# A change to a kernel

A Trainium2 kernel in Tile for eight cores. Each change is traced through the code before it is run; then its result is given, and at the end why.

## The inputs

From the reference program:

~~~python
D_MODEL = 1024
BATCH = 1
SEQ = 512
DEPTH = 2
CHUNK = 64
N_A = DEPTH - DEPTH // 2
N_B = DEPTH // 2
EPS = 1e-6
DN_HEADS = 8
DN_HEAD_DIM = 128
DN_W = DN_HEADS * DN_HEAD_DIM
DN_CONV = 4
SW_Q_HEADS = 16
SW_KV_HEADS = 2
SW_HEAD_DIM = 64
SW_W = SW_Q_HEADS * SW_HEAD_DIM
SW_KV_W = SW_KV_HEADS * SW_HEAD_DIM
WINDOW = 128
WINDOW_CHUNKS = WINDOW // CHUNK
MEM_LEN = 256
MEM_HEADS = 4
MEM_HEAD_DIM = 128
MEM_W = MEM_HEADS * MEM_HEAD_DIM
D_FF = -(-8 * D_MODEL // (3 * 256)) * 256
A_IN = 4 * DN_W + 2 * DN_HEADS + MEM_W
A_OUT = DN_W + MEM_W
B_IN = SW_W + MEM_W
B_OUT = SW_W + MEM_W
kernel_name = 'yoco_gated_deltanet_swa_sink_alibi_memory'
~~~

The reference program's inputs, by name, type and shape, before any split over the cores:

~~~text
x: bfloat16 [1, 512, 1024]
mem: bfloat16 [1, 256, 1024]
a_norm: bfloat16 [1, 1024]
a_w_in: bfloat16 [1, 1024, 4624]
a_conv: bfloat16 [1, 4, 3072]
a_A_log: bfloat16 [1, 8]
a_dt_bias: bfloat16 [1, 8]
a_out_norm: bfloat16 [1, 128]
a_w_out: bfloat16 [1, 1536, 1024]
kv_norm: bfloat16 [1024]
w_kv: bfloat16 [1024, 256]
k_norm: bfloat16 [64]
b_norm: bfloat16 [1, 1024]
b_w_in: bfloat16 [1, 1024, 1536]
b_q_norm: bfloat16 [1, 64]
b_sinks: bfloat16 [1, 16]
b_w_out: bfloat16 [1, 1536, 1024]
mem_norm: bfloat16 [2, 1024]
w_mem_kv: bfloat16 [2, 1024, 1024]
mem_q_norm: bfloat16 [2, 128]
mem_k_norm: bfloat16 [2, 128]
ffn_norm: bfloat16 [2, 1024]
w_gate_up: bfloat16 [2, 1024, 5632]
w_down: bfloat16 [2, 2816, 1024]
~~~

## The kernel

This version passes the check below. Parts that the changes do not touch are left out, as marked.

~~~python
from concourse import mybir
import concourse.bass as bass
AF = mybir.ActivationFunctionType
ALU = mybir.AluOpType
AX = mybir.AxisListType
BF = mybir.dt.bfloat16
HF = mybir.dt.float16
F32 = mybir.dt.float32
I32 = mybir.dt.int32
ENGINES = {mybir.EngineType.Activation, mybir.EngineType.SP, mybir.EngineType.PE, mybir.EngineType.DVE,
           mybir.EngineType.Pool}
GROUPS = [list(range(8))]
EPS = 1e-6
NL = "natural_log_exp_and_others"
ET_SET = "exp_and_others"
CORES = ("core_a", "core_b", "hbm")
KO = (0, 1, 4, 5, 2, 3, 6, 7)
AG2 = "R p f -> S p R f"
AG3 = "R p k f -> S p k R f"
A2A = "R p S f -> S p R f"
def input_shard_spec():
    return {
        "x": (None, CORES, None),
        "w_mem_kv": (None, None, CORES),
        "w_down": (None, CORES, None),
        "a_A_log": (None, CORES),
        "a_dt_bias": (None, CORES),
    }
def kernel(tc, ins, outs):
    nc = tc.nc
    with tc.sbuf_pool(name="sb", bufs=1) as pool, tc.psum_pool(name="pp", bufs=8) as pp:
        with tc.manual_schedule(engines=ENGINES):
            _body(tc, nc, pool, pp, ins, outs[0])
def _body(tc, nc, pool, pp, ins, out):
    V, S, PE, G, SP = nc.vector, nc.scalar, nc.tensor, nc.gpsimd, nc.sync
    count = [0]
    cur_pool = [pool]
    F5 = ("f5", 4)
    G1 = ("g1", 4)
    TAGS = {"hall": 6, "xall": ("hall", 6), "part": ("hall", 6), "rx": ("hall", 6),
            "w4": 4, "wproj": 4, "wgu": 1, "wdn": 1, "wout": 1,
            "xrow": 2, "hT": 3, "BT": 6, "X": 4, "XT": 4, "Y": 4,
            "junk": 2, "hb": 2, "ffna": 3, "ffnt": F5, "ffnu": F5,
            "bqr": F5, "bqln": F5, "kTt": F5, "qTt": F5, "vTt": F5, "zTt": F5, "kln": F5, "kr": F5, "Gm": F5,
            "dg": F5, "mj": 1,
            "lr": 2, "rz": 2, "so": 2, "ge": 1,
            "kraw": G1, "kg": G1, "ksq": G1, "db": G1, "sqk": G1, "W0": G1, "kst": G1, "ETr": G1, "vst": G1, "wn": G1, "un": G1, "R": G1,
            "mqsq": 1, "mqn": 1, "mqT": 1, "mpe": 1, "mpn": 1, "mpT": 1, "mo": 2}
    MAIN = {"hall", "xall", "part", "rx", "w4", "wproj", "wgu", "wdn", "wout", "xrow", "hT", "junk", "hb",
            "mqsq", "mqn", "mqT", "mpe", "mpn", "mpT", "mo", "mqss", "mqln", "mqrs", "mnm", "msm", "mrc", "ss", "ln", "rs"}
    def sb(shape, dt=BF, name=None, main=False):
        count[0] += 1
        kw = {}
        if name in TAGS:
            v = TAGS[name]
            kw = dict(tag=v[0], bufs=v[1]) if isinstance(v, tuple) else dict(tag=name, bufs=v)
        p = pool if main or name in MAIN else cur_pool[0]
        return p.tile(list(shape), dt, name="%s_%d" % (name or "t", count[0]), **kw)
    def mb(shape, dt=BF, name=None):
        return sb(shape, dt, name, main=True)
    class Scope:
        def __init__(self, name):
            self.cm = tc.sbuf_pool(name=name, bufs=1)
            cur_pool[0] = self.cm.__enter__()
        def close(self):
            self.cm.__exit__(None, None, None)
            cur_pool[0] = pool
    def ps(shape, dt=F32):
        return pp.tile(list(shape), dt, name="bank", tag="bank")
    def act(out_, in_, func, **kw):
        return S.activation(out_, in_, func, **kw)
    def exchange(pieces, kind, pattern, between=None):
        with tc.collective(replica_groups=GROUPS, shared_outs=[o for o, _ in pieces], sems=len(pieces)) as cc:
            incs = []
            for sem, (o, i) in zip(cc.sems, pieces):
                if callable(i):
                    i = i()
                incs.append(cc.remote_dma_broadcast_einops(o, i, remote_sem=sem, **{kind: pattern}))
            if between is not None:
                between()
            for sem, inc, (o, _) in zip(cc.sems, incs, pieces):
                cc.wait_inc(sem, inc, acquire=[o])
    def gate(dst, src):
        G.tensor_copy(dst, src)
# ... lines 85 to 87 left out
    S.dma_start(out=x0[64:128, :], in_=xin[:, 512:1024])
    vecA = sb([8, 128], BF, "vecA")
    S.dma_start(out=vecA[:], in_=ins["a_norm"][0].rearrange("(k c) -> k c", c=128))
    S.preload_act_table_set(NL)
    pid_sp = SP.partition_id()
    pid_v = V.partition_id()
    vecs = [sb([40, 128], BF, "vecB"), sb([64, 128], BF, "vecC"), sb([16, 128], BF, "vecD")]
    rows = {}
    r0 = [0, 0, 0]
    def vec(b, key, src, n, eng=SP):
        eng.dma_start(out=vecs[b][r0[b]:r0[b] + n, :], in_=src)
        rows[key] = (b, r0[b])
        r0[b] += n
# ... lines 101 to 104 left out
    SP.dma_start(out=wba[:], in_=win[:, :, 4096:4112])
    wproj = [sb([128, 8, 128], BF, "wproj") for _ in range(4)]
    wk, wq, wv, wz = wproj
    def load_proj(w, j):
        SP.dma_start(out=w[:], in_=win[:, :, bass.ds(pid_sp * 128 + j * 1024, 128)])
    mem = sb([128, 2, 1024], BF, "w4")
    SP.dma_start(out=mem[:], in_=ins["mem"][0].rearrange("(t p) d -> p t d", p=128))
    wmem = sb([128, 2, 8, 128], BF, "w4")
    for i in range(2):
        SP.dma_start(out=wmem[:, i, :, :], in_=ins["w_mem_kv"][i].rearrange("(k p) n -> p k n", p=128))
    for j in range(3):
        vec(0, "conv%d" % j, ins["a_conv"][0][:, bass.ds(pid_sp * 128 + j * 1024, 128)], 4)
    vec(0, "mk", ins["mem_k_norm"][:, :], 2)
    alog = sb([128, 2], BF, "alog")
# ... lines 119 to 125 left out
    V.tensor_tensor(out=xr[:], in0=ii[:], in1=jj[:], op=ALU.bitwise_xor)
# ... lines 127 to 129 left out
    V.tensor_tensor(out=dif[:], in0=ii[:], in1=jj[:], op=ALU.subtract)
# ... lines 131 to 133 left out
    def pool_pow(o, i, e):
        G.tensor_tensor(out=o, in0=i, in1=pows[:, e:e + 1].to_broadcast([128, i.shape[-1]]), op=ALU.pow)
# ... lines 136 to 141 left out
    pairsum = mb([128, 128], F32, "pairsum")
    V.scalar_tensor_tensor(pairsum[:], xrf[:], 64.0, ident32[:], ALU.is_equal, ALU.add)
    epst = mb([128, 1], F32, "epst")
    V.memset(epst[:], EPS)
# ... lines 146 to 150 left out
    G.memset(warmt[:], 0.0)
    def warm(n, cols=512):
        p = ps([128, 512])
        for i in range(n):
            PE.matmul(p[:, 0:cols], lhsT=warmt[:, 0:128], rhs=warmt[:, 0:cols], start=True, stop=True)
    def halves(t):
        return [t[:, 0:256], t[:, 256:512]]
    def row_norm(xs, fill=0):
        ss = sb([128, 2], F32, "ss")
        for a in range(2):
            junk = sb([128, 256], BF, "junk")
            act(junk[:], xs[a], AF.Square, accum_out=ss[:, a:a + 1])
        p = ps([128, 1])
        for a in range(2):
            PE.matmul(p[:], lhsT=pairsum[:], rhs=ss[:, a:a + 1], start=(a == 0), stop=(a == 1))
        if fill:
            warm(fill)
        ln = sb([128, 1], F32, "ln")
        act(ln[:], p[:], AF.Ln, scale=1.0 / 1024.0, bias=epst[:])
        rs = sb([128, 1], F32, "rs")
        act(rs[:], ln[:], AF.Exp, scale=-0.5)
        pts = []
        for a in range(2):
            hb = sb([128, 256], HF, "hb")
            V.tensor_scalar(hb[:], xs[a], rs[:], None, ALU.mult)
            pt = ps([128, 2, 128], HF)
            for j in range(2):
                PE.transpose(pt[:, j, :], hb[:, j * 128:(j + 1) * 128], identh[:])
            pts.append(pt)
        return pts
    def add_halves(o, p, x):
        for a in range(2):
            V.tensor_tensor(out=halves(o)[a], in0=halves(p)[a], in1=halves(x)[a], op=ALU.add)
    def kpos(k):
        return (k % 4) // 2 * 4 + k // 4 * 2 + k % 2
    def gain_out(pts, g):
        h = sb([128, 8, 64], HF, "hT")
        gv = g.rearrange("p (h a b) -> p a b h", h=2, a=2)
        for a in range(2):
            V.tensor_tensor(
                out=h[:, a * 4:(a + 1) * 4, :].rearrange("p (h b) q -> p b h q", h=2),
                in0=pts[a][:].rearrange("p b (h q) -> p b h q", h=2),
                in1=gv[:, a].unsqueeze(3).to_broadcast([128, 2, 2, 64]), op=ALU.mult)
        return h
    def gather(h, between=None):
        a = [sb([128, 4, 512], HF, "hall") for _ in range(2)]
        exchange([(a[n][:].rearrange("p k (r f) -> p k r f", r=8), h[:, n * 4:n * 4 + 4, :]) for n in range(2)],
                 "repeat", AG3, between)
        return lambda k: a[kpos(k) // 4][:, kpos(k) % 4, :]
    ones32 = mb([128, 128], F32, "ones32")
    V.memset(ones32[:], 1.0)
# ... lines 202 to 214 left out
    def level_consts(ls):
        for l in ls:
            ge = sb([128, 128], F32, "ge")
            V.tensor_scalar(ge[:], xm[:], float(2 ** l), None, ALU.is_ge)
            m = mb([128, 128], HF, "lmask")
            V.scalar_tensor_tensor(m[:], xm[:], float(2 ** (l + 1)), ge[:], ALU.is_lt, ALU.mult)
            lmask.append(m)
# ... lines 222 to 228 left out
    def load_cols(b):
        p = ps([128, r0[b]], BF)
        PE.transpose(p[:], vecs[b][0:r0[b], :], identb[0:r0[b], 0:r0[b]])
        vcs[b] = mb([128, r0[b]], F32, "vc")
        V.tensor_copy(vcs[b][:], p[:])
    def col(key, n=1, off=0):
        b, r = rows[key]
        return vcs[b][:, r + off:r + off + n]
    scope = Scope("a")
    load_cols(2)
    dconv = mb([128, 12, 128], BF, "dconv")
    xpads = []
    memT = sb([128, 8, 256], BF, "w4")
    wmg = sb([128, 2, 8, 128], HF, "w4")
    mss = sb([128, 2], F32, "mss")
    mrs = sb([128, 2], F32, "mrs")
# ... lines 245 to 266 left out
        V.tensor_tensor(out=mevb[:], in0=onesb[:].unsqueeze(1).to_broadcast([128, 2, 128]),
                        in1=mev[:].unsqueeze(2).to_broadcast([128, 2, 128]), op=ALU.mult)
# ... lines 269 to 288 left out
    def mem_keys():
        kraw, kg, ksq = pkh
        pks = ps([128, 2, 256])
        for i in range(2):
            PE.matmul(pks[:, i, :], lhsT=ones128[:], rhs=ksq[:, i, :], start=True, stop=False)
            for t in range(2):
                PE.matmul(pks[:, i, t * 128:(t + 1) * 128], lhsT=mevb[:, t, :], rhs=identb[:], start=False, stop=(t == 1))
        kln = sb([128, 2, 256], F32, "kln")
        act(kln[:], pks[:], AF.Ln)
        kr = sb([128, 2, 256], F32, "kr")
        act(kr[:], kln[:], AF.Exp, scale=-0.5)
        kr_.append(kr)
    def mem_keys2():
        kraw, kg, ksq = pkh
        pv = ps([128, 2, 2, 128], HF)
        for i in range(2):
            for t in range(2):
                PE.transpose(pv[:, i, t, :], kraw[:, i, t * 128:(t + 1) * 128], identh[:])
        for i in range(2):
            act(kg[:, i, :], kraw[:, i, :], AF.Copy, scale=col("mk", 1, i))
        G.tensor_tensor(out=kvsel[:, 0, :, :], in0=kg[:], in1=kr_[0][:], op=ALU.mult)
        return pv
    def mem_values(pv):
        for t in range(2):
            act(kvsel[:, 1, :, t * 128:(t + 1) * 128], pv[:, :, t, :], AF.Copy, scale=mrs[:, t:t + 1])
    def mem_send():
        kvmine = sb([128, 2, 256], HF, "kvmine")
        V.tensor_copy(kvmine[:].unsqueeze(1), kvsel[:, bass.ds(pid_v // 4, 1), :, :])
        exchange([(mkv[:].rearrange("p r i c -> p r (i c)"), kvmine[:].rearrange("p i c -> p (i c)"))], "repeat", AG2,
                 lambda: load_rest(kvmine[0:1, 0, 0:1]))
    pkh, kr_ = [], []
    hall = gather(h0, during_gather)
# ... lines 321 to 339 left out
    for e in range(2):
        SP.dma_start(out=sinkb[e * 64:(e + 1) * 64, :], in_=ins["b_sinks"][:, e * 8:(e + 1) * 8].to_broadcast([64, 8]))
    def load_ffn(i, after=None):
        w = sb([128, 2, 8, 352], BF, "wgu")
        if after is not None:
            gate(w[0:1, 0, 0, 0:1], after)
        src = ins["w_gate_up"][i].rearrange("(k p) n -> p k n", p=128)
        for g in range(2):
            SP.dma_start(out=w[:, g, :, :], in_=src[:, :, bass.ds(pid_sp * 352 + g * 2816, 352)])
        d = sb([128, 3, 1024], BF, "wdn")
        if after is None:
            load_down(i, d)
        return w, d
    def load_down(i, d):
        SP.dma_start(out=d[:, 0:2, :], in_=ins["w_down"][i][0:256, :].rearrange("(k p) n -> p k n", p=128))
        SP.dma_start(out=d[0:96, 2, :], in_=ins["w_down"][i][256:352, :])
    wout, ffnw, wqb = [], [], []
    wkv = mb([128, 8, 256], BF, "wkv")
    winb = ins["b_w_in"][0].rearrange("(k p) n -> p k n", p=128)
    def load_rest(after):
        w = sb([128, 12, 1024], BF, "wout")
        wout.append(w)
        gate(w[0:1, 8, 0:1], after)
        src = ins["a_w_out"][0].rearrange("(k p) n -> p k n", p=128)
        for a in (2, 0, 1):
            SP.dma_start(out=w[:, a * 4:(a + 1) * 4, :], in_=src[:, a * 4:(a + 1) * 4, :])
        ffnw.append(load_ffn(0))
        SP.dma_start(out=wkv[:], in_=ins["w_kv"][:, :].rearrange("(k p) n -> p k n", p=128))
    mkv = mb([128, 8, 2, 256], HF, "mkv")
    def bc4(t):
        return t.unsqueeze(2).to_broadcast([128, 4, 128])
    def c4(t):
        return t.rearrange("p (c i) -> p c i", c=4)
    def rep4(t):
        return t.unsqueeze(1).to_broadcast([128, 4, 128])
    def project(w, p=None, part=(0, 8)):
        p = ps([128, 512]) if p is None else p
        for n in range(*part):
            k = KO[n]
            PE.matmul(p[:], lhsT=w[:, k, :], rhs=hall(k), start=(n == 0), stop=(n == 7))
        return p
    def silu_tanh(p, name):
        t = sb([128, 512], F32, name + "t")
        act(t[:], p[:], AF.Tanh, scale=0.5)
        return t
    def silu2(p, name, t=None):
        t = silu_tanh(p, name) if t is None else t
        o = sb([128, 512], HF, name)
        V.scalar_tensor_tensor(o[:], t[:], 1.0, p[:], ALU.add, ALU.mult)
        return o
    def conv(j, xp, pc=None, taps=(0, 4)):
        pc = ps([128, 512]) if pc is None else pc
        for tap in range(*taps):
            PE.matmul(pc[:], lhsT=dconv[:, j * 4 + tap, :], rhs=xp[:, tap:tap + 512], start=(tap == 0), stop=(tap == 3))
        return pc
    pba = ps([128, 4, 16])
    for t in range(4):
        for k in range(8):
            PE.matmul(pba[:, t, :], lhsT=hall(k)[:, t * 128:(t + 1) * 128], rhs=wba[:, k, :],
                      start=(k == 0), stop=(k == 7))
    ta = sb([128, 4, 1], F32, "ta")
    V.tensor_scalar(ta[:], pba[:, :, bass.ds(pid_v + 8, 1)], alog[:, 1:2], None, ALU.add)
    az = sb([128, 4], F32, "az")
    V.scalar_tensor_tensor(az[:], ta[:, :, 0], -1.0, ta[:, :, 0], ALU.mult, ALU.max)
    tb = sb([128, 4, 1], F32, "tb")
    V.tensor_copy(tb[:], pba[:, :, bass.ds(pid_v, 1)])
    expa = sb([128, 1], F32, "expa")
    act(expa[:], alog[:, 0:1], AF.Exp)
# ... lines 408 to 416 left out
    gr = sb([128, 4], F32, "gr")
    V.scalar_tensor_tensor(gr[:], ta[:, :, 0], 0.0, la[:], ALU.max, ALU.add)
    V.tensor_scalar(gr[:], gr[:], expa[:], -1.0, ALU.mult, ALU.mult)
    V.tensor_scalar(eb[:], eb[:], 1.0, None, ALU.add)
    beta = sb([128, 4], F32, "beta")
    V.reciprocal(beta[:], eb[:])
# ... lines 423 to 428 left out
    V.tensor_tensor(out=dg[:], in0=rep4(ident32[:]), in1=bc4(gc[:]), op=ALU.mult)
# ... lines 430 to 434 left out
    V.tensor_tensor(out=db[:], in0=rep4(identh[:]), in1=bc4(beta[:]), op=ALU.mult)
# ... lines 436 to 445 left out
    def hs(h):
        return slice(h * 256, h * 256 + 256)
    def cs(h):
        return slice(2 * h, 2 * h + 2)
    for h in range(2):
        for tap in range(4):
# ... lines 452 to 454 left out
    for h in range(2):
        kTt = sb([128, 256], F32, "kTt")
        act(kTt[:], pcks[h][:], AF.Tanh, scale=0.5)
        V.scalar_tensor_tensor(kT[:, hs(h)], kTt[:], 1.0, pcks[h][:], ALU.add, ALU.mult)
        V.tensor_tensor(out=sqk[:, hs(h)], in0=kT[:, hs(h)], in1=kT[:, hs(h)], op=ALU.mult)
    for h in range(2):
        Gm = sb([128, 2, 128], F32, "Gm")
        V.tensor_tensor(out=Gm[:], in0=pG[:, cs(h), :], in1=negm[:].unsqueeze(1).to_broadcast([128, 2, 128]), op=ALU.add)
        for c in range(2):
            act(ETs[h][:, c, :], Gm[:, c, :], AF.Exp, bias=ngc[:, 2 * h + c:2 * h + c + 1])
# ... lines 465 to 468 left out
    for h in range(2):
        for c in (2 * h, 2 * h + 1):
            PE.matmul(pss[:, c:c + 1], lhsT=sqk[:, c * 128:(c + 1) * 128], rhs=onesb[:, 0:1], start=True, stop=True)
            PE.matmul(pKK[:, c, :], lhsT=kT[:, c * 128:(c + 1) * 128], rhs=kT[:, c * 128:(c + 1) * 128],
                      start=True, stop=True)
    S.copy(xpads[1][:, 3:515], ppq[:])
    pv_ = mem_keys2()
    ssk = sb([128, 4], F32, "ssk")
    V.tensor_scalar(ssk[:], pss[:], 4.0 * EPS, None, ALU.add)
    rinv = sb([128, 4], F32, "rinv")
    V.reciprocal(rinv[:], ssk[:])
    W0 = sb([128, 4, 128], HF, "W0")
    MT = sb([128, 4, 128], HF, "MT")
    def level_mask(l, eng, parts=1):
        b = sb([128, 4, 128], HF, "BT")
        n = 4 // parts
        for a in range(parts):
            eng.tensor_tensor(out=b[:, a * n:(a + 1) * n, :], in0=MT[:, a * n:(a + 1) * n, :],
                              in1=lmask[l][:].unsqueeze(1).to_broadcast([128, n, 128]), op=ALU.mult)
        return b
    B0 = sb([128, 4, 128], HF, "BT")
    B1 = sb([128, 4, 128], HF, "BT")
    XT0 = []
    for h in range(2):
        for c in (2 * h, 2 * h + 1):
            V.scalar_tensor_tensor(W0[:, c, :], pB[:, c, :], rinv[:, c:c + 1], ETs[h][:, c - 2 * h, :], ALU.mult, ALU.mult)
        V.tensor_tensor(out=MT[:, cs(h), :], in0=pKK[:, cs(h), :], in1=W0[:, cs(h), :], op=ALU.mult)
        V.tensor_tensor(out=B0[:, cs(h), :], in0=MT[:, cs(h), :],
                        in1=lmask[0][:].unsqueeze(1).to_broadcast([128, 2, 128]), op=ALU.mult)
        XT = sb([128, 2, 128], HF, "XT")
        V.tensor_tensor(out=XT[:], in0=identh[:].unsqueeze(1).to_broadcast([128, 2, 128]), in1=B0[:, cs(h), :],
                        op=ALU.subtract)
        XT0.append(XT)
    V.tensor_tensor(out=B1[:], in0=MT[:], in1=rep4(lmask[1][:]), op=ALU.mult)
    ppv = project(wv)
    pcq = conv(0, xpads[1])
    S.copy(xpads[2][:, 3:515], ppv[:])
    expG = sb([128, 4, 128], F32, "expG")
    act(expG[:], pG[:], AF.Exp)
    mem_values(pv_)
    qt_ = silu_tanh(pcq, "qT")
    def mem_attention(i, h, result):
# ... lines 511 to 523 left out
        if i:
            act(ln[:], ss[:], AF.Ln, scale=1.0 / 128.0, bias=epst[:])
            act(rs[:], ln[:], AF.Exp, scale=-0.5)
        else:
            V.tensor_scalar(ln[:], ss[:], 1.0 / 128.0, EPS, ALU.mult, ALU.add)
            pool_pow(rs[:], ln[:], 0)
        yield
        qn = sb([128, 2, 128], F32, "mqn")
        V.tensor_tensor(out=qn[:], in0=pq[:].rearrange("p (a d) -> p a d", a=2),
                        in1=rs[:].unsqueeze(2).to_broadcast([128, 2, 128]), op=ALU.mult)
        yield
        pt = ps([128, 2, 128])
        for a in range(2):
            PE.transpose(pt[:, a, :], qn[:, a, :], ident32[:])
        yield
        qt = sb([128, 2, 128], HF, "mqT")
        V.tensor_scalar(qt[:], pt[:], col("mq", 1, i), 128.0 ** -0.5, ALU.mult, ALU.mult)
        yield
        psc = ps([128, 2, 256])
# ... lines 543 to 546 left out
        yield
        nm = sb([128, 2], F32, "mnm")
        V.tensor_reduce(out=nm[:], in_=psc[:], axis=AX.X, op=ALU.max, negate=True)
        yield
        pe = sb([128, 2, 256], HF, "mpe")
        sm = sb([128, 2], F32, "msm")
        for a in range(2):
            act(pe[:, a, :], psc[:, a, :], AF.Exp, bias=nm[:, a:a + 1], accum_out=sm[:, a:a + 1])
            yield
        rc = sb([128, 2], F32, "mrc")
        V.reciprocal(rc[:], sm[:])
        pn = sb([128, 2, 256], HF, "mpn")
        for a in range(2):
            V.tensor_scalar(pn[:, a, :], pe[:, a, :], rc[:, a:a + 1], None, ALU.mult)
        yield
        ptp = ps([128, 2, 2, 128], HF)
        for a in range(2):
            for t in range(2):
                PE.transpose(ptp[:, a, t, :], pn[:, a, t * 128:(t + 1) * 128], identh[:])
        yield
        pT = sb([128, 2, 2, 128], HF, "mpT")
        V.tensor_copy(pT[:], ptp[:])
        yield
        po = ps([128, 4, 64])
        for hd in range(4):
            f, a = hd // 2, hd % 2
            for t in range(2):
                PE.matmul(po[:, hd, :], lhsT=mkv[:, 4 + hd, i, t * 128:(t + 1) * 128],
                          rhs=pT[:, a, t, f * 64:(f + 1) * 64], start=(t == 0), stop=(t == 1))
        yield
        mo = sb([128, 4, 64], HF, "mo")
        S.copy(mo[:], po[:])
        result.append(mo)
        yield
    og = sb([128, 512], HF, "og")
    AT = sb([128, 4, 128], HF, "AT")
    ETr = sb([128, 4, 128], HF, "ETr")
    qd = sb([128, 4, 128], HF, "qd")
    sqq = sb([128, 512], BF, "sqq")
    kd = sb([128, 4, 128], HF, "kd")
    kb = sb([128, 4, 128], HF, "kb")
    vb = sb([128, 4, 128], HF, "vb")
    kst = sb([128, 4, 128], HF, "kst")
# ... lines 590 to 595 left out
    ppz = ps([128, 512])
    def pool_scale(o, i, sc, c0, n):
        G.tensor_tensor(out=o[:, c0:c0 + n, :], in0=i[:, c0:c0 + n, :],
                        in1=sc[:, c0:c0 + n].unsqueeze(2).to_broadcast([128, n, 128]), op=ALU.mult)
    def extras():
        qT = sb([128, 512], HF, "qT")
        for h in range(2):
            V.scalar_tensor_tensor(qT[:, hs(h)], qt_[:, hs(h)], 1.0, pcq[:, hs(h)], ALU.add, ALU.mult)
        pcv = ps([128, 512])
        conv(2, xpads[2], pcv, (0, 2))
# ... lines 606 to 615 left out
        vT = sb([128, 512], HF, "vT")
        V.scalar_tensor_tensor(vT[:, hs(0)], vt[:, hs(0)], 1.0, pcv[:, hs(0)], ALU.add, ALU.mult)
        yield
        S.copy(kst[:], ptk[:])
        V.scalar_tensor_tensor(vT[:, hs(1)], vt[:, hs(1)], 1.0, pcv[:, hs(1)], ALU.add, ALU.mult)
        pool_pow(nrm[:], ssk[:], 1)
        yield
# ... lines 623 to 625 left out
        yield
        S.copy(vst[:], ptv[:])
        project(wz, ppz, (0, 3))
        yield
# ... lines 630 to 645 left out
        zT = sb([128, 512], HF, "zT")
        V.scalar_tensor_tensor(zT[:, hs(0)], zt[:, hs(0)], 1.0, ppz[:, hs(0)], ALU.add, ALU.mult)
        for h in range(2):
            G.tensor_tensor(out=rE[:, cs(h)], in0=rinv[:, cs(h)], in1=ETs[h][:, :, 127], op=ALU.mult)
        pool_scale(kd, kst, rE, 0, 3)
        yield
        V.scalar_tensor_tensor(zT[:, hs(1)], zt[:, hs(1)], 1.0, ppz[:, hs(1)], ALU.add, ALU.mult)
        G.tensor_tensor(out=qd[:, 1:4, :], in0=c4(qT[:])[:, 1:4, :], in1=expG[:, 1:4, :], op=ALU.mult)
        yield
# ... lines 655 to 659 left out
        V.tensor_scalar(zs[:], zT[:], col("on"), 0.5, ALU.mult, ALU.mult)
        yield
    def delta():
        cur = []
        for h in range(2):
# ... lines 665 to 667 left out
            X = sb([128, 2, 128], HF, "X")
            if h:
                V.tensor_copy(X[:], pX[:])
            else:
                S.copy(X[:], pX[:])
            cur.append((X, XT0[h]))
        mem_send()
# ... lines 675 to 678 left out
        for l in range(1, 7):
# ... lines 680 to 685 left out
            for h in range(2):
                Y = sb([128, 2, 128], HF, "Y")
# ... lines 688 to 691 left out
            if l < 6:
                for h in range(2):
# ... lines 694 to 697 left out
                    pXs.append(p)
            else:
                warm(1)
            yield
            nxt = []
            if l < 6:
# ... lines 704 to 706 left out
                for h in range(2):
                    nx = sb([128, 2, 128], HF, "X")
                    S.copy(nx[:], pXs[h][:])
                    nxt.append(nx)
            p = ps([128, 4, 128])
# ... lines 712 to 717 left out
            for h in range(2):
                nxt_ = sb([128, 2, 128], HF, "XT")
                V.tensor_copy(nxt_[:], p[:, cs(h), :])
                xts.append(nxt_)
            nxt = list(zip(nxt or [None, None], xts))
            yield
            cur = nxt
        TT = [cur[c // 2][1][:, c % 2, :] for c in range(4)]
        warm(1)
        pw, pu = ps([128, 4, 128]), ps([128, 4, 128])
        for c in range(4):
# ... lines 729 to 731 left out
        un = sb([128, 4, 128], HF, "un")
        S.copy(un[:], pu[:])
        wn = sb([128, 4, 128], HF, "wn")
        V.tensor_copy(wn[:, 1:4, :], pw[:, 1:4, :])
        warm(1)
        yield
        pQ, pR = ps([128, 2, 128]), ps([128, 4, 128])
# ... lines 739 to 744 left out
        st = [None] + [sb([128, 128], HF, "st%d" % c) for c in range(1, 4)]
        S.copy(st[1][:], pSs[0][:])
        Qs = []
        for c in (1, 2):
            Q = sb([128, 128], HF, "Q%d" % c)
            V.scalar_tensor_tensor(Q[:], identh[:], expG[:, c, 127:128], pQ[:, c - 1, :], ALU.mult, ALU.add)
            Qs.append(Q)
        PE.matmul(pR[:, 1:4, :], lhsT=identh[:], rhs=qd[:, 1:4, :], start=True, stop=False)
        for c in range(1, 4):
            PE.matmul(pR[:, c, :], lhsT=wn[:, c, :], rhs=AT[:, c, :], start=False, stop=(c == 3))
        R = sb([128, 4, 128], HF, "R")
        S.copy(R[:, 1:4, :], pR[:, 1:4, :])
        PE.matmul(pOs[0][:, 0, :], lhsT=un[:, 0, :], rhs=AT[:, 0, :], start=True, stop=True)
        PE.matmul(pOs[0][:, 1, :], lhsT=un[:, 1, :], rhs=AT[:, 1, :], start=True, stop=False)
# ... lines 759 to 763 left out
        def square(h):
            so = sb([128, 256], BF, "so")
            act(so[:], pOs[h][:], AF.Square)
            oz = sb([128, 256], F32, "rz")
            V.tensor_tensor(out=oz[:], in0=pOs[h][:].rearrange("p c i -> p (c i)"), in1=zs[:, hs(h)], op=ALU.mult)
            sos.append(so)
            ozs.append(oz)
# ... lines 771 to 791 left out
    def out_part(i, p, src, ks, first, last):
        for n, k in enumerate(ks):
            for f in range(2):
                PE.matmul(p[f * 64:(f + 1) * 64, :], lhsT=src(k), rhs=wout[i][:, k, f * 512:(f + 1) * 512],
                          start=(first and n == 0), stop=(last and n == len(ks) - 1))
    mo = []
    def mem_out():
        po0s.append(ps([128, 512]))
        out_part(0, po0s[0], lambda k: mo[0][:, k - 8, :], range(8, 12), True, False)
        warm(4)
    ex, ms = extras(), mem_attention(0, h0, mo)
    for n, _ in enumerate(delta()):
# ... lines 804 to 806 left out
    for _ in ms:
        pass
    oall = mb([128, 8, 64], HF, "oall")
    exchange([(oall[:], og[:].rearrange("p (s f) -> p s f", s=8))], "rearrange", A2A, mem_out)
    scope.close()
    scope = Scope("b")
    def ffn(i, hall, xs, outs_, spread=None):
        wgu, wdn = ffnw[i]
        a = []
        for m in range(3):
            n = 128 if m < 2 else 96
            pg_, pu_ = ps([128, 512]), ps([128, 512])
            for kk in (KO[:4], KO[4:]):
                for g, p in ((0, pg_), (1, pu_)):
                    for k in kk:
                        PE.matmul(p[0:n, :], lhsT=wgu[:, g, k, m * 128:m * 128 + n], rhs=hall(k),
                                  start=(k == KO[0]), stop=(k == KO[7]))
            t = sb([128, 512], F32, "ffnt")
            act(t[0:n, :], pg_[0:n, :], AF.Tanh, scale=0.5)
            u = sb([128, 512], F32, "ffnu")
            V.scalar_tensor_tensor(u[0:n, :], t[0:n, :], 1.0, pg_[0:n, :], ALU.add, ALU.mult)
            av = sb([128, 512], HF, "ffna")
            V.scalar_tensor_tensor(av[0:n, :], u[0:n, :], 0.5, pu_[0:n, :], ALU.mult, ALU.mult)
            a.append(av)
        S.preload_act_table_set(NL)
        def down(j):
            def emit():
                part = sb([128, 8, 256], HF, "part")
                for s2 in range(4):
                    p = ps([128, 2, 256])
                    for s in range(2):
                        for m in range(3):
                            n = 128 if m < 2 else 96
                            for f in range(2):
                                c0 = f * 512 + j * 256
                                tok = (s2 * 2 + s) * 64
                                PE.matmul(p[f * 64:(f + 1) * 64, s, :], lhsT=a[m][0:n, tok:tok + 64],
                                          rhs=wdn[0:n, m, c0:c0 + 256], start=(m == 0), stop=(m == 2))
                    if s2 % 2:
                        S.copy(part[:, s2 * 2:s2 * 2 + 2, :], p[:])
                    else:
                        V.tensor_copy(part[:, s2 * 2:s2 * 2 + 2, :], p[:])
                return part[:]
            return emit
        rx = [sb([128, 8, 256], HF, "rx") for _ in range(2)]
        def finish(j):
            p = ps([128, 256])
            for r in range(8):
                PE.matmul(p[:], lhsT=identh[:], rhs=rx[j][:, r, :], start=(r == 0), stop=(r == 7))
            V.tensor_tensor(out=outs_[j], in0=p[:], in1=xs[:, j * 256:(j + 1) * 256], op=ALU.add)
        n = 2 if spread is None else 4
        with tc.collective(replica_groups=GROUPS, shared_outs=[t[:] for t in rx + (spread or [])], sems=n) as cc:
            incs = [cc.remote_dma_broadcast_einops(rx[j][:], down(j)(), remote_sem=cc.sems[j], rearrange=A2A)
                    for j in range(2)]
            warm(2)
            for j in range(2):
                cc.wait_inc(cc.sems[j], incs[j], acquire=[rx[j][:]])
                finish(j)
                if spread is None:
                    warm(3)
                else:
                    incs.append(cc.remote_dma_broadcast_einops(spread[j][:], outs_[j], remote_sem=cc.sems[2 + j], repeat=AG2))
            for j in range(2, n):
                cc.wait_inc(cc.sems[j], incs[j], acquire=[spread[j - 2][:]])
        return rx
    po0 = po0s[0]
    out_part(0, po0, lambda k: oall[:, k, :], range(8), False, True)
    x1 = sb([128, 512], F32, "xrow")
    add_halves(x1, po0, x0)
    h1 = gain_out(row_norm(halves(x1), 3), col("ffn_norm0", 8))
    S.preload_act_table_set(ET_SET)
    hall1 = gather(h1, lambda: warm(9))
    gate(wmq[1][0:1, 0, 0:1], hall1(7)[0:1, 0:1])
    for a in range(4):
        w = sb([128, 2, 1024], BF, "w4")
        if a == 0:
            gate(w[0:1, 0, 0:1], hall1(7)[0:1, 0:1])
        SP.dma_start(out=w[:], in_=winb[:, a * 2:a * 2 + 2, 0:1024])
        wqb.append(w)
    SP.dma_start(out=wmq[1][:], in_=winb[:, :, 1024:1536])
    alib = sb([128, 8, 128], F32, "alib")
    di = sb([128, 128], I32, "di")
    G.iota(di[:], pattern=[[-1, 128]], base=64, channel_multiplier=1)
    df = sb([128, 128], F32, "df")
    V.tensor_copy(df[:], di[:])
    V.tensor_scalar(df[64:128, :], df[64:128, :], -64.0, None, ALU.add)
    V.scalar_tensor_tensor(df[:], df[:], -1.0, df[:], ALU.mult, ALU.min)
    for t in range(8):
        V.tensor_scalar(alib[0:64, t, :], df[0:64, :], 2.0 ** (-(t + 1) / 2.0), None, ALU.mult)
        V.tensor_scalar(alib[64:128, t, :], df[64:128, :], 2.0 ** (-(t + 9) / 2.0), None, ALU.mult)
    val = sb([128, 8], F32, "val")
    G.memset(val[:], 0.0)
    G.memset(val[:, 0:1], -1e30)
    vcol = sb([128, 1], F32, "vcol")
    V.tensor_copy(vcol[:], val[:, bass.ds(pid_v, 1)])
    V.tensor_scalar(alib[:, :, 0:64], alib[:, :, 0:64], vcol[:], None, ALU.add)
    scs = [sb([128, 2, 129], F32, "sc%d" % g) for g in range(4)]
    for g in range(4):
        V.tensor_copy(scs[g][:, :, 128:129], sinkb[:, g % 2 * 4 + g // 2:g % 2 * 4 + g // 2 + 3:2].unsqueeze(2))
    kvall = sb([128, 9, 256], HF, "kvall")
    G.memset(kvall[:, 0, :], 0.0)
    kng = sb([128, 1], F32, "kng")
    V.tensor_scalar(kng[:], col("kn"), col("bq"), 64.0 ** -0.5, ALU.mult, ALU.mult)
    x2 = sb([128, 512], F32, "xrow")
    rx = ffn(0, hall1, x1, halves(x2))
    ffnw.append(load_ffn(1, after=rx[1][0:1, 0, 0:1]))
    pt2 = row_norm(halves(x2), 3)
    hk = gain_out(pt2, col("kv_norm", 8))
    hb_ = gain_out(pt2, col("b_norm", 8))
    mo2 = []
    ma = mem_attention(1, hb_, mo2)
    def mem_steps(n):
        for _ in range(n):
            next(ma, None)
    def load_out1():
        w1 = sb([128, 12, 1024], BF, "wout")
        wout.append(w1)
        gate(w1[0:1, 0, 0:1], kvm[0:1, 0:1])
        SP.dma_start(out=w1[:, 8:12, :], in_=ins["b_w_out"][0][1024:1536, :].rearrange("(k p) n -> p k n", p=128))
        for e in range(2):
            SP.dma_start(out=w1[e * 64:(e + 1) * 64, 0:8, :],
                         in_=ins["b_w_out"][0][e * 512:(e + 1) * 512, :].rearrange("(t d) n -> d t n", d=64))
        load_down(1, ffnw[1][1])
    pkT = ps([128, 2, 64])
    for k in range(8):
        PE.matmul(pkT[:, 0, :], lhsT=wkv[:, k, 0:128], rhs=hk[:, kpos(k), :], start=(k == 0), stop=(k == 7))
    for k in range(8):
# ... lines 934 to 938 left out
    pvv = ps([128, 128])
    for k in range(8):
        for f in range(2):
            PE.matmul(pvv[f * 64:(f + 1) * 64, :], lhsT=hk[:, kpos(k), :], rhs=wkv[:, k, 128:256], start=(k == 0), stop=(k == 7))
    mem_steps(4)
    pks_ = ps([128, 128])
    PE.matmul(pks_[:], lhsT=blk64s[:], rhs=ksq_[:], start=True, stop=True)
    kvm = sb([128, 256], HF, "kvm")
    kln_ = sb([128, 128], F32, "knln")
    act(kln_[:], pks_[:], AF.Ln, bias=epst[:])
    act(kln_[:], kln_[:], AF.Exp, scale=-0.5)
    V.tensor_copy(kvm[:, 128:256], pvv[:])
    V.scalar_tensor_tensor(kvm[:, 0:128], pkT[:].rearrange("p a q -> p (a q)"), kng[:], kln_[:], ALU.mult, ALU.mult)
    kcat = sb([128, 2, 128], HF, "kcat")
    vcat = sb([128, 128], HF, "vcat")
    exchange([(kvall[:, 1:9, :], kvm[:])], "repeat", AG2, load_out1)
    mem_steps(2)
    V.tensor_copy(kcat[:, :, 64:128], kvm[:, 0:128].rearrange("p (a q) -> p a q", a=2))
    V.tensor_copy(vcat[64:128, :], kvm[64:128, 128:256])
    pq = ps([128, 512])
    for k in range(8):
        if k == 3:
            mem_steps(2)
        if k == 6:
            mem_steps(1)
        for f in range(2):
            PE.matmul(pq[f * 64:(f + 1) * 64, :], lhsT=hb_[:, kpos(k), :],
                      rhs=wqb[k // 2][:, k % 2, f * 512:(f + 1) * 512], start=(k == 0), stop=(k == 7))
    mem_steps(2)
    warm(3)
    qraw, qTs, sqs = [], [], []
    ss8 = sb([128, 8], F32, "ss8")
    for a in range(2):
        q = sb([128, 256], HF, "qraw%d" % a)
        if a:
            V.tensor_copy(q[:], pq[:, 256:512])
        else:
            S.copy(q[:], pq[:, 0:256])
        qraw.append(q)
    for a in range(2):
        sq = sb([128, 4, 64], F32, "qsq%d" % a)
        act(sq[:], pq[:, a * 256:(a + 1) * 256].rearrange("p (t d) -> p t d", t=4), AF.Square)
        sqs.append(sq)
    for a in range(2):
        pt = ps([128, 2, 128], HF)
        for u in range(2):
            PE.transpose(pt[:, u, :], qraw[a][:, u * 128:(u + 1) * 128], identh[:])
        t = sb([128, 2, 128], HF, "bqT%d" % a)
        if a:
            S.copy(t[:], pt[:])
        else:
            V.tensor_copy(t[:], pt[:])
        qTs.append(t)
    for a in range(2):
        V.tensor_reduce(out=ss8[:, a * 4:(a + 1) * 4], in_=sqs[a][:], axis=AX.X, op=ALU.add)
    act(ss8[:], ss8[:], AF.Ln, scale=1.0 / 64.0, bias=epst[:])
    rs8 = sb([128, 8], F32, "rs8")
    act(rs8[:], ss8[:], AF.Exp, scale=-0.5)
    V.tensor_copy(kcat[:, :, 0:64].unsqueeze(1),
                  kvall[:, bass.ds(pid_v, 1), 0:128].rearrange("p r (a q) -> p r a q", a=2))
    V.tensor_copy(vcat[0:64, :].unsqueeze(1), kvall[0:64, bass.ds(pid_v, 1), 128:256])
    warm(3)
    pas = []
    for a in range(2):
        p = ps([128, 4, 128])
        for i in range(4):
            for e in range(2):
                PE.matmul(p[e * 64:(e + 1) * 64, i, :],
                          lhsT=qTs[i // 2][a * 64:(a + 1) * 64, i % 2, e * 64:(e + 1) * 64],
                          rhs=kcat[a * 64:(a + 1) * 64, int(e != a), :], start=True, stop=True)
        pas.append(p)
    warm(4)
    prs_, dens, prns = [], [], []
    pos = [ps([128, 4, 64]) for _ in range(2)]
    def normalise(g, eng):
        rd = sb([128, 2], F32, "rd%d" % g)
        V.reciprocal(rd[:], dens[g][:])
        prn = sb([128, 2, 128], HF, "probn%d" % g)
        for i in range(2):
            V.tensor_scalar(prn[:, i, :], prs_[g][:, i, 0:128], rd[:, i:i + 1], None, ALU.mult)
        ppt = ps([128, 2, 128], HF)
        for i in range(2):
            PE.transpose(ppt[:, i, :], prn[:, i, :], identh[:])
        pT = sb([128, 2, 128], HF, "pTb%d" % g)
        if eng is S:
            S.copy(pT[:], ppt[:])
        else:
            V.tensor_copy(pT[:], ppt[:])
        return pT
    def values(g, pT):
        i0 = g % 2 * 2
        for e in range(2):
            PE.matmul(pos[g // 2][e * 64:(e + 1) * 64, i0:i0 + 2, :], lhsT=vcat[:, e * 64:(e + 1) * 64],
                      rhs=pT[:, :, e * 64:(e + 1) * 64], start=True, stop=True)
    pTs = []
    for g in range(4):
        a, i0 = g // 2, g % 2 * 2
        nm = sb([128, 2], F32, "nmx%d" % g)
        for i in range(2):
            t = 2 * (i0 + i) + a
            V.scalar_tensor_tensor(scs[g][:, i, 0:128], pas[a][:, i0 + i, :], rs8[:, t:t + 1], alib[:, t, :],
                                   ALU.mult, ALU.add)
        V.tensor_reduce(out=nm[:], in_=scs[g][:], axis=AX.X, op=ALU.max, negate=True)
        pr_ = sb([128, 2, 129], HF, "prob%d" % g)
        den = sb([128, 2], F32, "den%d" % g)
        if g == 0:
            mem_steps(1)
        for i in range(2):
            act(pr_[:, i, :], scs[g][:, i, :], AF.Exp, bias=nm[:, i:i + 1], accum_out=den[:, i:i + 1])
        prs_.append(pr_)
        dens.append(den)
        mem_steps(2)
        if g >= 2:
            pTs.append(normalise(g - 2, V))
        warm(3 if g < 3 else 1)
    mem_steps(20)
    po1 = ps([128, 512])
    out_part(1, po1, lambda k: mo2[0][:, k - 8, :], range(8, 12), True, False)
    pTs.append(normalise(2, V))
    for g in range(2):
        values(g, pTs[g])
    pTs.append(normalise(3, S))
    obs = [sb([128, 4, 64], HF, "ob%d" % a) for a in range(2)]
    V.tensor_copy(obs[0][:], pos[0][:])
    for g in range(2, 4):
        values(g, pTs[g])
    S.copy(obs[1][:], pos[1][:])
    out_part(1, po1, lambda k: obs[k % 2][:, k // 2, :], (0, 2, 4, 6, 1, 3, 5, 7), False, True)
    warm(2)
    x3 = sb([128, 512], F32, "xrow")
    add_halves(x3, po1, x2)
    h3 = gain_out(row_norm(halves(x3), 3), col("ffn_norm1", 8))
    S.preload_act_table_set(ET_SET)
    hall3 = gather(h3, lambda: warm(9))
    xo = [sb([128, 256], BF, "xo%d" % j) for j in range(2)]
    xall = [sb([128, 8, 256], BF, "xall") for _ in range(2)]
    ffn(1, hall3, x3, [t[:] for t in xo], xall)
    ov = out[0].rearrange("(r q) (h j c) -> j h q r c", r=8, h=2, j=2)
    for j in range(2):
        SP.dma_start(out=ov[j][0], in_=xall[j][0:64, :, :])
        S.dma_start(out=ov[j][1], in_=xall[j][64:128, :, :])
    scope.close()
~~~

## The check

Each version is built for the chip and then run in the instruction-level simulator with its race detector on. The run must end, and the outputs must be finite and agree with the reference within bounds. A version can fail by a data race, a semaphore race, a deadlock, NaN or inf, wrong values, a read of memory that it has not written, or a refusal by the build. The simulator fills memory that was never written with NaN and refuses most reads of bytes that still belong to an earlier tile. Tile gives a tile its slot at its first write; tiles of one tag take their slots in the order in which the code first writes them, while other ready work may be reordered; a deadlock over slots is found when the kernel is built.

## Change 1, to the kernel above

~~~diff
--- before.py
+++ after.py
@@ -565,7 +565,10 @@
                 PE.transpose(ptp[:, a, t, :], pn[:, a, t * 128:(t + 1) * 128], identh[:])
         yield
         pT = sb([128, 2, 2, 128], HF, "mpT")
-        V.tensor_copy(pT[:], ptp[:])
+        if i:
+            S.copy(pT[:], ptp[:])
+        else:
+            V.tensor_copy(pT[:], ptp[:])
         yield
         po = ps([128, 4, 64])
         for hd in range(4):
@@ -830,44 +833,46 @@
             a.append(av)
         S.preload_act_table_set(NL)
         def down(j):
-            def emit():
-                part = sb([128, 8, 256], HF, "part")
-                for s2 in range(4):
-                    p = ps([128, 2, 256])
-                    for s in range(2):
-                        for m in range(3):
-                            n = 128 if m < 2 else 96
-                            for f in range(2):
-                                c0 = f * 512 + j * 256
-                                tok = (s2 * 2 + s) * 64
-                                PE.matmul(p[f * 64:(f + 1) * 64, s, :], lhsT=a[m][0:n, tok:tok + 64],
-                                          rhs=wdn[0:n, m, c0:c0 + 256], start=(m == 0), stop=(m == 2))
-                    if s2 % 2:
-                        S.copy(part[:, s2 * 2:s2 * 2 + 2, :], p[:])
-                    else:
-                        V.tensor_copy(part[:, s2 * 2:s2 * 2 + 2, :], p[:])
-                return part[:]
-            return emit
-        rx = [sb([128, 8, 256], HF, "rx") for _ in range(2)]
+            part = sb([128, 8, 128], HF, "part")
+            for s4 in range(2):
+                p = ps([128, 4, 128])
+                for s in range(4):
+                    for m in range(3):
+                        n = 128 if m < 2 else 96
+                        for f in range(2):
+                            c0 = f * 512 + j * 128
+                            tok = (s4 * 4 + s) * 64
+                            PE.matmul(p[f * 64:(f + 1) * 64, s, :], lhsT=a[m][0:n, tok:tok + 64],
+                                      rhs=wdn[0:n, m, c0:c0 + 128], start=(m == 0), stop=(m == 2))
+                if s4:
+                    S.copy(part[:, 4:8, :], p[:])
+                else:
+                    V.tensor_copy(part[:, 0:4, :], p[:])
+            return part[:]
+        rx = [sb([128, 8, 128], HF, "rx") for _ in range(4)]
         def finish(j):
-            p = ps([128, 256])
+            p = ps([128, 128])
             for r in range(8):
                 PE.matmul(p[:], lhsT=identh[:], rhs=rx[j][:, r, :], start=(r == 0), stop=(r == 7))
-            V.tensor_tensor(out=outs_[j], in0=p[:], in1=xs[:, j * 256:(j + 1) * 256], op=ALU.add)
-        n = 2 if spread is None else 4
-        with tc.collective(replica_groups=GROUPS, shared_outs=[t[:] for t in rx + (spread or [])], sems=n) as cc:
-            incs = [cc.remote_dma_broadcast_einops(rx[j][:], down(j)(), remote_sem=cc.sems[j], rearrange=A2A)
-                    for j in range(2)]
-            warm(2)
-            for j in range(2):
+            V.tensor_tensor(out=outs_[j // 2][:, j % 2 * 128:j % 2 * 128 + 128], in0=p[:],
+                            in1=xs[:, j * 128:(j + 1) * 128], op=ALU.add)
+        with tc.collective(replica_groups=GROUPS, shared_outs=[t[:] for t in rx] + (spread or []),
+                           sems=4 if spread is None else 8) as cc:
+            incs = [cc.remote_dma_broadcast_einops(rx[j][:], down(j), remote_sem=cc.sems[j], rearrange=A2A)
+                    for j in range(4)]
+            for j in range(4):
                 cc.wait_inc(cc.sems[j], incs[j], acquire=[rx[j][:]])
                 finish(j)
                 if spread is None:
-                    warm(3)
+                    warm(1)
                 else:
-                    incs.append(cc.remote_dma_broadcast_einops(spread[j][:], outs_[j], remote_sem=cc.sems[2 + j], repeat=AG2))
-            for j in range(2, n):
-                cc.wait_inc(cc.sems[j], incs[j], acquire=[spread[j - 2][:]])
+                    incs.append(cc.remote_dma_broadcast_einops(
+                        spread[j], outs_[j // 2][:, j % 2 * 128:j % 2 * 128 + 128],
+                        remote_sem=cc.sems[4 + j], repeat=AG2))
+            if spread is None:
+                warm(2)
+            for j in range(4, len(incs)):
+                cc.wait_inc(cc.sems[j], incs[j], acquire=[spread[j - 4]])
         return rx
     po0 = po0s[0]
     out_part(0, po0, lambda k: oall[:, k, :], range(8), False, True)
@@ -909,7 +914,7 @@
     V.tensor_scalar(kng[:], col("kn"), col("bq"), 64.0 ** -0.5, ALU.mult, ALU.mult)
     x2 = sb([128, 512], F32, "xrow")
     rx = ffn(0, hall1, x1, halves(x2))
-    ffnw.append(load_ffn(1, after=rx[1][0:1, 0, 0:1]))
+    ffnw.append(load_ffn(1, after=rx[3][0:1, 0, 0:1]))
     pt2 = row_norm(halves(x2), 3)
     hk = gain_out(pt2, col("kv_norm", 8))
     hb_ = gain_out(pt2, col("b_norm", 8))
@@ -957,15 +962,13 @@
     V.tensor_copy(vcat[64:128, :], kvm[64:128, 128:256])
     pq = ps([128, 512])
     for k in range(8):
-        if k == 3:
+        if k == 6:
             mem_steps(2)
-        if k == 6:
-            mem_steps(1)
         for f in range(2):
             PE.matmul(pq[f * 64:(f + 1) * 64, :], lhsT=hb_[:, kpos(k), :],
                       rhs=wqb[k // 2][:, k % 2, f * 512:(f + 1) * 512], start=(k == 0), stop=(k == 7))
-    mem_steps(2)
-    warm(3)
+    mem_steps(1)
+    warm(2)
     qraw, qTs, sqs = [], [], []
     ss8 = sb([128, 8], F32, "ss8")
     for a in range(2):
@@ -984,19 +987,16 @@
         for u in range(2):
             PE.transpose(pt[:, u, :], qraw[a][:, u * 128:(u + 1) * 128], identh[:])
         t = sb([128, 2, 128], HF, "bqT%d" % a)
-        if a:
-            S.copy(t[:], pt[:])
-        else:
-            V.tensor_copy(t[:], pt[:])
+        V.tensor_copy(t[:], pt[:])
         qTs.append(t)
+    V.tensor_copy(kcat[:, :, 0:64].unsqueeze(1),
+                  kvall[:, bass.ds(pid_v, 1), 0:128].rearrange("p r (a q) -> p r a q", a=2))
+    V.tensor_copy(vcat[0:64, :].unsqueeze(1), kvall[0:64, bass.ds(pid_v, 1), 128:256])
     for a in range(2):
         V.tensor_reduce(out=ss8[:, a * 4:(a + 1) * 4], in_=sqs[a][:], axis=AX.X, op=ALU.add)
     act(ss8[:], ss8[:], AF.Ln, scale=1.0 / 64.0, bias=epst[:])
     rs8 = sb([128, 8], F32, "rs8")
     act(rs8[:], ss8[:], AF.Exp, scale=-0.5)
-    V.tensor_copy(kcat[:, :, 0:64].unsqueeze(1),
-                  kvall[:, bass.ds(pid_v, 1), 0:128].rearrange("p r (a q) -> p r a q", a=2))
-    V.tensor_copy(vcat[0:64, :].unsqueeze(1), kvall[0:64, bass.ds(pid_v, 1), 128:256])
     warm(3)
     pas = []
     for a in range(2):
@@ -1041,20 +1041,17 @@
         V.tensor_reduce(out=nm[:], in_=scs[g][:], axis=AX.X, op=ALU.max, negate=True)
         pr_ = sb([128, 2, 129], HF, "prob%d" % g)
         den = sb([128, 2], F32, "den%d" % g)
-        if g == 0:
-            mem_steps(1)
         for i in range(2):
             act(pr_[:, i, :], scs[g][:, i, :], AF.Exp, bias=nm[:, i:i + 1], accum_out=den[:, i:i + 1])
         prs_.append(pr_)
         dens.append(den)
-        mem_steps(2)
-        if g >= 2:
-            pTs.append(normalise(g - 2, V))
+        mem_steps((3, 3, 2, 0)[g])
+        if g:
+            pTs.append(normalise(g - 1, V))
         warm(3 if g < 3 else 1)
     mem_steps(20)
     po1 = ps([128, 512])
     out_part(1, po1, lambda k: mo2[0][:, k - 8, :], range(8, 12), True, False)
-    pTs.append(normalise(2, V))
     for g in range(2):
         values(g, pTs[g])
     pTs.append(normalise(3, S))
@@ -1072,7 +1069,7 @@
     hall3 = gather(h3, lambda: warm(9))
     xo = [sb([128, 256], BF, "xo%d" % j) for j in range(2)]
     xall = [sb([128, 8, 256], BF, "xall") for _ in range(2)]
-    ffn(1, hall3, x3, [t[:] for t in xo], xall)
+    ffn(1, hall3, x3, [t[:] for t in xo], [t[:, :, c:c + 128] for t in xall for c in (0, 128)])
     ov = out[0].rearrange("(r q) (h j c) -> j h q r c", r=8, h=2, j=2)
     for j in range(2):
         SP.dma_start(out=ov[j][0], in_=xall[j][0:64, :, :])
~~~

### Trace

1. Hunks in order.
 - `mpT`: for `i` = 1 the PSUM to SBUF copy goes from VectorE to ScalarE.
 - `down`, `rx`, `finish` and the collective of `ffn`: two pieces of 256 columns become four of 128. `part` and `rx` become [128, 8, 128] HF; there are four `rx` and four `part`, all under tag `hall`. Semaphores: 4 without `spread`, 8 with it.
 - `load_ffn(1, after=rx[3]...)`: the gate reads the last `rx`.
 - `mem_steps` and `warm` counts change around `pq`.
 - `bqT1` is copied by VectorE; the `kcat` and `vcat` copies move up.
 - Softmax loop: new step counts, and `normalise(g - 1, V)` for g = 1, 2, 3.
 - The last `ffn` call passes four slices of the two `xall` as `spread`.

2. Is `S.copy(pT[:], ptp[:])` legal? ScalarE reads PSUM at any dtype, and the output is SBUF fp16. The next reader is the `po` matmul on `pT`, a tracked dependency. Closed by the Trainium skill's PSUM page on engine access.

3. Do the new `down` indices cover the same product? For j = 0..3, `c0 = f * 512 + j * 128` gives 0, 128, 256, 384 and 512, 640, 768, 896, each 128 wide: all 1024 columns once. `tok` is (s4*4+s)*64 = 0..448. `p` is [128, 4, 128] fp32, 2048 B, one bank. The accumulation groups run one after another per s and f; for f = 0 and f = 1 the written quadrants differ. Each group opens with `start=(m == 0)`; that clears bits over the bank on the written quadrants but not data, and earlier s groups are already closed when the next opens. Values agree.

4. Does `finish` write what is later read? j = 0, 1 write columns 0:128 and 128:256 of `outs_[0]`; j = 2, 3 those of `outs_[1]`. `xs[:, j*128:...]` matches, since `outs_[1]` stands for columns 256:512. In the last layer slice j of `spread` is `xall[j // 2][:, :, c:c+128]` with c = 0, 128, 0, 128. The output DMAs read whole `xall` tiles after all four waits. Values and indices hold.

5. Semaphores: with `spread`, sends 0..3 use `sems[0..3]`, broadcasts use `sems[4 + j]` = 4..7, and the final loop waits j = 4..7 with `spread[j - 4]`. `incs` holds 8 entries then. Without `spread`, `len(incs)` is 4 and that loop is empty. One semaphore per piece, so no count is shared. Closed.

6. Does tag `hall` have slots enough in layer 0? `TAGS` gives `"hall": 6`, and `part`, `rx`, `xall` are `("hall", 6)`. Entering `ffn(0, ...)`, the two `hall1` tiles are live and the first gather's two are past their last readers in `project`. Four `rx` take the other four slots. `part0` and `part1` take the slots of `hall1` once the gate-up matmuls end. `part2` must wait until a slot returns; the earliest is that of `part0`, when send 0 has read it. That waits on nothing issued after `part2` in the printed lines, so layer 0 can go on.

7. And in layer 1? Old totals in the collective: 2 `rx` + 2 `xall` + 2 `part` = 6, exactly the tag. New: 4 `rx` + 2 `xall` = 6, before any `part`. The smaller tiles do not help: slots are counted per tag, sized to the largest tile, and remain six.

8. When does each of those six take its slot? The collective opens with `shared_outs=[t[:] for t in rx] + (spread or [])`. These are buffers that peers write, so a core can declare them ready only when they have addresses and their former contents are no longer read. That declaration precedes any peer's send, and is named at entry, before `down(0)` is emitted. On this reading the four `rx` and both `xall` hold all six slots at entry; `hall3`'s two are among those reused, after the gate-up matmuls.

9. Who then frees a slot for `part0`? Its first write is `V.tensor_copy(part[:, 0:4, :], p[:])`. `rx[0]` is released after the matmuls of `finish(0)`, which follow `cc.wait_inc(cc.sems[0], incs[0], ...)`, whose increments come from every core's send of its own `part0`. `xall` is released after the output DMAs, later still. So `part0` waits for `rx[0]`, and `rx[0]` waits for `part0`: a cycle, the same on all cores. Were the slots given only at the local sends, four `rx` plus recycled `part` slots would fit and `xall` would follow as `rx` are freed; the printed lines do not show that internal order, so a doubt remains.

10. `gate` on `rx[3]`: read after `wait_inc` of piece 3 acquires it, and the slot stays held until the gate. Closed.

11. The moved `kcat` and `vcat` copies read `kvall`, filled by the `exchange` above them, and `memset` row 0. They come before the score matmuls, which read `kcat`. `wmq`, `mkv` and the other generator inputs are unaffected by the step counts, and `mem_steps(20)` still drains the generator before `mo2[0]` is read. The unseen first lines of `mem_attention` are not judged.

12. `normalise` order: g = 1, 2, 3 append groups 0, 1, 2, and `normalise(3, S)` appends 3. `dens[g - 1]` and `prs_[g - 1]` exist by then. `values(0)`, `values(1)` use `pTs[0]`, `pTs[1]`. All correct. PSUM: `pas` holds two banks, and `pos` takes banks at `values`; short-lived transposes and warm tiles rotate through the rest.

13. Weighing: arithmetic, indices, semaphores and operands close. What stands is the tag `hall`, left at 6 slots while layer 1's collective names six shared tiles and then needs a seventh for `part0`. If the shared outputs are placed at entry, as their role demands, the cycle holds on every schedule and would be found at the build. The forecast is a deadlock over slots, with some doubt over the moment of placement.

Verdict before the run: it deadlocks (chance of passing: 36 in 100).

### Result

The version deadlocked.

~~~text
concourse.bass_interp.DeadlockException: Deadlock detected!
Tile part_348_1998 (needed by I-2024, InstTensorCopy from kernel.py::850) is waiting for a slot of tag 'hall' of pool 'sb' (bufs=6); all of that tag's slots are held by rx_344_1992, rx_345_1993, rx_346_1994, rx_347_1995, xall_333_1917, xall_334_1918.
If the tiles on a line above must be live at the same time, raise bufs= for their tag or give some of them another tag.
Core 0, ins I-2051, InstRemoteDMABroadcastHostgenTriggerAnt from kernel.py::861 deadlocked waiting for instruction I-2024, InstTensorCopy from kernel.py::850 to complete in instruction I-2051
Core 0, ins I-2051, InstRemoteDMABroadcastHostgenTriggerAnt from kernel.py::861 deadlocked waiting for instruction I-2050, InstTensorCopy from kernel.py::848 to complete in instruction I-2051
Core 0, ins I-2078, InstTensorCopy from kernel.py::850 deadlocked waiting for instruction I-2024, InstTensorCopy from kernel.py::850 to start in instruction I-2078
Core 0, ins I-2104, InstTensorCopy from kernel.py::848 deadlocked waiting for instruction I-2024, InstTensorCopy from kernel.py::850 to start in instruction I-2104
Core 0, ins I-2104, InstTensorCopy from kernel.py::848 deadlocked waiting for instruction I-2050, InstTensorCopy from kernel.py::848 to start in instruction I-2104
Core 0, ins I-2105, InstRemoteDMABroadcastHostgenTriggerAnt from kernel.py::861 deadlocked waiting for instruction I-2104, InstTensorCopy from kernel.py::848 to complete in instruction I-2105
Core 0, ins I-2105, InstRemoteDMABroadcastHostgenTriggerAnt from kernel.py::861 deadlocked waiting for instruction I-2078, InstTensorCopy from kernel.py::850 to complete in instruction I-2105
Core 0, ins I-2105, InstRemoteDMABroadcastHostgenTriggerAnt from kernel.py::861 deadlocked waiting for instruction I-2051, InstRemoteDMABroadcastHostgenTriggerAnt from kernel.py::861 to start in instruction I-2105
[cut]
~~~

## Trying a fix

Steps 7 to 9 of the trace found this fault: part_348_1998 waits for tag 'hall' (bufs=6), held by rx_344 to rx_347 and xall_333 and xall_334. The repair must leave part two of the six slots; pairing the receive pieces in two tiles does so without more SBUF.

~~~diff
--- before.py
+++ after.py
@@ -850,5 +850,6 @@
                     V.tensor_copy(part[:, 0:4, :], p[:])
             return part[:]
-        rx = [sb([128, 8, 128], HF, "rx") for _ in range(4)]
+        rxt = [sb([128, 2, 8, 128], HF, "rx") for _ in range(2)]
+        rx = [t[:, n, :, :] for t in rxt for n in range(2)]
         def finish(j):
             p = ps([128, 128])
~~~

Two receive tiles of 4096 bytes per partition and two xall fill four slots, so part0 and part1 get the two that hall3 leaves. Then part2 and part3 reuse those slots once sends 0 and 1 have read them, which needs no finish. The four pieces stay disjoint and keep their semaphores, and the space total is unchanged. New risks are the acquisition of half a tile and a race or value fault in the finer broadcasts that the deadlock hid. Chance of passing: 85 in 100.

The patched version passed the check.

The run confirms that two paired `rx` tiles leave room for the sends, and that the disjoint halves carry right values; the patched version was not run on a chip. The patch cures the fault and keeps all four pieces. It gives up the separate release of each `rx`. "The repair must leave part two of the six slots" is false: one would break the cycle, with `part1` following send 0. Raising `"hall": 6` is another place; its room is not shown.

## Why change 1 failed

Tiles of one tag share its slots by count, whatever their sizes, and a slot comes free only after its tile's last use. The sharing is written in `TAGS`. Before the change, two `rx` and two `xall` in the last layer left two slots for the two `part`, so each send had its buffer before any receive buffer had to be released. After it, four `rx` and two `xall` hold all six, and none of them can be released before `part0` has been written and sent.

On a chip. The build stops while the instructions are being ordered, so no program exists and nothing reaches a chip.

The trace in hindsight. The forecast was right, by the real cause; steps 7 to 9 decided it.

Step 3 is false in "The accumulation groups run one after another per s and f": `f` is the inner loop under `m`, so the groups of f = 0 and f = 1 are open together. They write different quadrants, so the values stand.

The doubt in steps 8 and 9 about when slots are given is settled: the message lists all the shared tiles as holders while the first `part` waits. That placement at entry was an inference until then.

Steps 11 and 12 rest in part on left-out lines of `mem_attention`. The deadlock does not test them, but the patched version differs only in how `rx` is allocated, so it carries the same moved copies and step counts, and it passed as a whole. Step 6 on layer 0 is consistent with the message, which names `xall`, so the last layer.

To carry over. When a change splits a collective into more pieces, count every tile in `shared_outs` as held together, per tag and not in bytes, and check that a slot is left for the send buffer whose sending must come before any of them is released.
